# A change to a kernel

A Trainium2 kernel in raw Bass. Each change is traced through the code before it is run; then its result is given, and at the end why.

## The inputs

From the reference program:

~~~python
D_MODEL = 1024
BATCH = 1
SEQ = 128
DEPTH = 1
DEC_BATCH = 1
DEC_SEQ = 1024
PAST_LEN = 256
GRID_W = 64
D_MIX = D_MODEL
POOL_W = D_MIX // 2
POOL_WINDOWS = (2, 4, 8, 16)
N_POOL_GROUPS = 4
POOL_GROUP_DIM = POOL_W // N_POOL_GROUPS
MLSTM_W = D_MIX - POOL_W
MLSTM_HEADS = 4
MLSTM_HEAD_DIM = MLSTM_W // MLSTM_HEADS
QK_CONV_W = 3
CHUNK = 64
D_FF = 2816
N_GATE_COLS = 4 * MLSTM_HEADS
IN_COLS = POOL_W + 4 * MLSTM_W + N_GATE_COLS
ALPHA = (2.0 * DEPTH) ** 0.25
BETA = (8.0 * DEPTH) ** -0.25
LN_EPS = 1e-5
kernel_name = 'hybrid_pool_mlstm_diffusion_step'
_drawn_inputs = setup_inputs
def setup_inputs(seed: int = 0) -> dict:
    key = jax.random.key(seed)
    ks = jax.random.split(key, 26)
    f32 = jnp.float32
    def nrm(k, shape, s):
        return jax.random.normal(k, shape, f32) * s
    H, DH = MLSTM_HEADS, MLSTM_HEAD_DIM
    gate_base = jnp.array([0.0, 3.0, 0.0, 3.0], f32)[None, :, None]
    return {
        'x_prompt': nrm(ks[0], (BATCH, SEQ, D_MODEL), 1.0),
        'x_sample': nrm(ks[1], (DEC_BATCH, DEC_SEQ, D_MODEL), 1.0),
        'c': nrm(ks[2], (DEC_BATCH, D_MODEL), 1.0),
        'state_C': nrm(ks[3], (DEC_BATCH, DEPTH, 2, H, DH, DH), DH ** -0.5),
        'state_n': nrm(ks[4], (DEC_BATCH, DEPTH, 2, H, DH), 0.5),
        'state_m': nrm(ks[5], (DEC_BATCH, DEPTH, 2, H), 1.0),
        'c_ctx': nrm(ks[6], (D_MODEL,), 1.0),
        'w_ada': nrm(ks[7], (DEPTH, D_MODEL, 6 * D_MODEL), D_MODEL ** -0.5),
        'b_ada': nrm(ks[8], (DEPTH, 6 * D_MODEL), 0.02),
        'w_in': nrm(ks[9], (DEPTH, D_MODEL, IN_COLS), D_MODEL ** -0.5),
        'b_gates': (gate_base + nrm(ks[10], (DEPTH, 4, H), 0.5)).reshape(DEPTH, N_GATE_COLS),
        'w_qk_conv': nrm(ks[11], (DEPTH, QK_CONV_W, 2 * MLSTM_W), QK_CONV_W ** -0.5),
        'hn_g': 1.0 + nrm(ks[12], (DEPTH, MLSTM_W), 0.05),
        'w_pool': nrm(ks[13], (DEPTH, N_POOL_GROUPS, POOL_GROUP_DIM, POOL_GROUP_DIM), POOL_GROUP_DIM ** -0.5),
        'pool_scale': 1.0 + nrm(ks[14], (DEPTH, POOL_W), 0.05),
        'w_out': nrm(ks[15], (DEPTH, D_MIX, D_MODEL), BETA * D_MIX ** -0.5),
        'ln1_g': 1.0 + nrm(ks[16], (DEPTH, D_MODEL), 0.05),
        'ln1_b': nrm(ks[17], (DEPTH, D_MODEL), 0.02),
        'w_up': nrm(ks[18], (DEPTH, D_MODEL, 2 * D_FF), D_MODEL ** -0.5),
        'w_dw': nrm(ks[19], (DEPTH, 3, 3, D_FF), 1.0 / 3.0),
        'b_dw': nrm(ks[20], (DEPTH, D_FF), 0.02),
        'w_down': nrm(ks[21], (DEPTH, D_FF, D_MODEL), BETA * D_FF ** -0.5),
        'ln2_g': 1.0 + nrm(ks[22], (DEPTH, D_MODEL), 0.05),
        'ln2_b': nrm(ks[23], (DEPTH, D_MODEL), 0.02),
    }
def setup_inputs(seed=0):
    import zlib
    import numpy as np
    out = dict(_drawn_inputs(seed))
    spreads = {}
    factors = {'state_C': 8.0,
     'state_n': 8.0,
     'state_m': 8.0,
     'hn_g': 8.0,
     'pool_scale': 4.685,
     'ln1_b': 2.748,
     'b_dw': 8.0,
     'ln2_b': 2.913}
    for name, (base, spread) in spreads.items():
        noise = np.random.default_rng([zlib.crc32(name.encode()), seed]).standard_normal(out[name].shape)
        drawn = base * np.exp(spread * noise) if base else spread * noise
        out[name] = __import__('jax').numpy.asarray(drawn.astype(out[name].dtype))
    for name, factor in factors.items():
        out[name] = (out[name] * factor).astype(out[name].dtype)
    return out
~~~

## The kernel

This version passes the check below. Parts that the changes do not touch are left out, as marked.

~~~python
import concourse.bass as bass
from concourse import mybir
import numpy as np
from contextlib import ExitStack
F32 = mybir.dt.float32
F32R = mybir.dt.float32r
ALU = mybir.AluOpType
ACT = mybir.ActivationFunctionType
P = 128
DM = 1024
KT = DM // P
LAT, CTX = 1024, 128
T = LAT + CTX
NT = T // P
LT = NT - 1
# ... lines 16 to 18 left out
H = 4
# ... lines 20 to 28 left out
RAWN = 4
NPROJ = 16
N_ACT_TAP = 6
U_LO = 28
U_C = 2 * NPROJ
U_OUT = U_C + 2 * H
U_UP = U_OUT + NG * KT * 2
# ... lines 36 to 40 left out
V_C, V_CC, V_BADA, V_HN, V_PS, V_CONV, V_BDW, NV = 0, 8, 16, 64, 68, 72, 96, 118
# ... lines 42 to 63 left out
GATE_JOBS = {(4, 2): "gT", (6, 1): "grow", (8, 0): "mcol", (9, 2): "tok"}
# ... lines 65 to 70 left out
assert ada_done(2 * NPROJ) == N_ADA2 * KT
ADA_COLS = {min(n for n in range(3, 2 * NPROJ) if ada_done(n) >= KT * (j + 1)) + 2: j for j in range(N_ADA2)}
# ... lines 73 to 77 left out
def layer(nc, x_prompt, x_sample, c, state_C, state_n, state_m, c_ctx, w_ada, b_ada, w_in, b_gates,
          w_qk_conv, hn_g, w_pool, pool_scale, w_out, ln1_g, ln1_b, w_up, w_dw, b_dw, w_down,
          ln2_g, ln2_b, inv_count, y_prompt, y_sample, new_C, new_n, new_m, scan_rows, gate_rows, pool_out, x1_rows):
    with ExitStack() as stack, nc.allow_non_contiguous_dma(reason="normaliser column of the state, stabiliser rows"):
# ... lines 82 to 90 left out
        raw = place("raw", [P, RAWN, UC])
# ... lines 92 to 143 left out
        tok = place("tok", [P, 3, P])
# ... lines 145 to 154 left out
        kw = place("kw", [P, 2, H, P])
# ... lines 156 to 213 left out
        ps = stack.enter_context(nc.psum_tensor("ps", [P, 8, 512], F32))
        raw_in = [sem(f"raw_in{b}") for b in range(RAWN)]
# ... lines 216 to 241 left out
        pe_s, p_ready, pe_kt, kw_ready = ([sem(f"{n}{d}") for d in both] for n in ("pe_s", "p_ready", "pe_kt", "kw_ready"))
        pe_num, num_used, pe_u, u_used = ([sem(f"{n}{d}") for d in both] for n in ("pe_num", "num_used", "pe_u", "u_used"))
# ... lines 244 to 270 left out
        def x_rows(x_s, x_p, t):
            return x_s[0, t * P:(t + 1) * P, :] if t < LT else x_p[0, :, :]
        def who(t):
            return int(t >= LT)
# ... lines 275 to 282 left out
        def scan_chunks(s):
            return (s, LT - 1 - s) if s < LT else (LT, LT)
        def row0(d, ck):
            return DIR * d + ck
        def rows_of(d, ck):
            return slice(row0(d, ck), row0(d, ck) + NT * (H - 1) + 1, NT)
        NSTEP = NT
# ... lines 290 to 294 left out
        def lo_ready(n):
            pool_mix, pool_up, dve_down = U_OUT - U_LO, (U_OUT + U_UP) // 2 - U_LO, (U_UP - U_OUT) // 2 + U_LO
            if n < U_LO:
                return wlo_dve, n + 1
            if n < U_OUT:
                return wlo_pool, n - U_LO + 1
            if n < U_UP:
                return (wlo_pool, pool_mix + (n - U_OUT) // 2 + 1) if n % 2 else (wlo_dve, U_LO + (n - U_OUT) // 2 + 1)
# ... lines 303 to 313 left out
        def wait_raw_free(eng, n):
            if n >= RAWN:
                wait_lo(eng, n - RAWN)
        def h_bank(ck):
            return 5 if ck < LT else 7
        def raw_wait(eng, n):
            eng.wait_ge(raw_in[n % RAWN], 16 * (n // RAWN + 1))
        final = [(s, ck) for s in range(LT // 2, LT) for ck in scan_chunks(s)] + [(LT, LT)]
        block = stack.enter_context(nc.Block())
        @block.sync
        def _(sp):
# ... lines 325 to 336 left out
            def load_proj(n):
                wait_raw_free(sp, n)
                tile, half = proj_unit(n)
                col = proj_col(tile)
                sp.dma_start(raw[:, n % RAWN, :].rearrange("p (k n) -> p k n", k=KH),
                             proj_v[:, half * KH:(half + 1) * KH, col:col + P]
                             ).then_inc(raw_in[n % RAWN], 16)
# ... lines 344 to 347 left out
            load_proj(0)
            load_proj(1)
            for i in range(3, N_LOAD1):
                load_ada1(i)
            load_proj(2)
            load_proj(3)
# ... lines 354 to 369 left out
                sp.dma_start(pool_out[0, :, g, grp(r)], pohi[:, :].bitcast(F32)).then_inc(pohi_out, 16)
                sp.wait_ge(polo_ready, po_n + 1)
                sp.dma_start(pool_out[1, :, g, grp(r)], polo[:, :].bitcast(F32)).then_inc(polo_out, 16)
                po_n += 1
            pairs = 0
            for n in range(2 * NPROJ):
                if n + RAWN < U_OUT:
                    load_proj(n + RAWN)
                if n >= 23:
                    spill_pool()
                while pairs < N_ADA2 * KT // 2 and 2 * (pairs - 1) <= (0, 0, 2, 4, ADA_FIRST)[min(n, 4)] + ada_done(n - 1) - ADA_FIRST:
                    blk, pair = 4 + pairs // 4, pairs % 4
                    if pairs >= 2:
                        sp.wait_ge(ada_used, pairs - 1)
                    sp.dma_start(adaw[:, pairs % 2, :, :], ada_v[:, 2 * pair:2 * pair + 2, blk * AC:(blk + 1) * AC]
                                 ).then_inc(ada_in[pairs % 2], 16)
                    pairs += 1
                if n == 12:
                    sp.wait_ge(exps_ready, 1)
                    sp.dma_start(scan_rows[0], nM[:, :]).then_inc(rows_out, 16)
                    sp.dma_start(scan_rows[1], ai[:, :]).then_inc(rows_out, 16)
                    for d in both:
                        sp.dma_start(new_m[0, 0, d].rearrange("(h a) -> h a", a=1),
                                     gcol[rows_of(d, LT), 3:4]).then_inc(state_out, 16)
            def scan_load(s):
                for d in both:
                    if s >= 2:
                        sp.wait_ge(pe_num[d], 2 * (s - 1))
                    sp.dma_start(Dm[:, s % 2, d, :, :], scan_rows[0, rows_of(d, scan_chunks(s)[d]), :].partition_broadcast(P)
                                 ).then_inc(dm_in[s % 2][d], 16)
                if s < LT:
                    for d in both:
                        if s >= 1:
                            sp.wait_ge(pe_num[d], 2 * s)
                        sp.dma_start(Qa[:, d, :, :], scan_rows[1, rows_of(d, scan_chunks(s)[d]), :].partition_broadcast(P)
                                     ).then_inc(qa_in[d], 16)
            while po_n < 11:
                spill_pool()
            sp.wait_ge(rows_out, 32)
            sp.wait_ge(pe_ada, N_ADA1 + N_ADA2)
            sp.wait_ge(tok_ready, 1)
            sp.wait_ge(pool_y, 4)
            scan_load(0)
            for d in both:
                sp.dma_start(Cs[:, d, :, 0:P], state_C[0, 0, d].rearrange("h k v -> k h v")).then_inc(cs_in, 16)
                sp.dma_start(Cs[:, d, :, P:P + 1],
                             state_n[0, 0, d].rearrange("h (k a) -> k h a", a=1)).then_inc(cs_in, 16)
            while po_n < 12:
# ... lines 418 to 436 stand in the diff
                sp.dma_start(new_n[0, 0, d].rearrange("h (k a) -> k h a", a=1), Cs[:, d, :, P:P + 1]).then_inc(state_out, 16)
            def load_x(t):
                if t >= 4:
                    sp.wait_ge(y_out[t % 4], 16 * (t // 4))
                    sp.wait_ge(tb_ready, t - 3)
                sp.dma_start(yt[:, t % 4, :], x_rows(x_sample, x_prompt, t)).then_inc(y_in[t % 4], 16)
            def store_x1(t):
                sp.wait_ge(x1_ready, t + 1)
                sp.dma_start(x1_rows[t], yt[:, t % 4, :]).then_inc(y_out[t % 4], 16)
            for n in range(U_OUT + RAWN, U_UP):
                g, r = divmod(n - U_OUT, 2 * KT)
                if n in (U_OUT + 5, U_OUT + 6):
                    for d in both:
                        sp.wait_ge(pe_kt[d], NSTEP)
                        sp.wait_ge(pe_s[d], NSTEP)
                    row, vector = ((0, ln1_g), (1, ln1_b))[n - U_OUT - 5]
                    sp.dma_start(lnrows[:, row, :], vector[0].partition_broadcast(P)).then_inc(ln_in, 16)
                if n == U_OUT + 8:
                    for d in both:
                        sp.wait_ge(pe_u[d], 2 * NSTEP - 2)
                    sp.wait_ge(gate_out, 16)
                    load_gate_rows(sp, grows, 0, grows_in)
                if n == U_OUT + 12:
                    sp.wait_ge(mixlo_ready, NG)
                if U_OUT + 12 <= n < U_OUT + 12 + GT:
                    load_x(n - U_OUT - 12)
                if g >= 1:
                    if r == 2:
                        load_x(GT * g)
                    if r == 12:
                        store_x1(GT * g - 3)
                    if r == 14:
                        load_x(GT * g + 1)
                        store_x1(GT * g - 2)
                if g >= 2 and r == 0:
                    load_x(GT * g - 1)
                    store_x1(GT * (g - 1) - 1)
                load_out(n)
            load_x(NT - 1)
            store_x1(GT * (NG - 1) - 1)
            up_v = w_up[0].rearrange("(k p) n -> p k n", p=P)
            def load_up(i, col):
                for q in range(4):
                    if i is None:
                        wait_raw_free(sp, U_UP + q)
                    else:
                        free, count = lo_ready(U_UP + q)
                        sp.wait_ge(free, 4 * i + (count - RAWN))
# ... lines 485 to 508 left out
            for g in range(NG):
                peeled = 8 if g == 0 else 0
                for r in range(peeled):
                    load_down(r % 4, r // 2 * P, *lo_ready(U_DOWN + r - RAWN))
                for first, last in ((2, 4), (4, 6), (6, 8), (8, FT // 2)) if g == 0 else ((0, 5), (5, 6), (6, 8), (8, FT // 2)):
                    with sp.Fori(first, last) as pair:
                        for q in range(4):
                            free, count = lo_ready(U_DOWN + g * GU + 8 + q)
                            load_down(q, pair * (2 * P) + q // 2 * P, free, 4 * pair + (count - 8 - RAWN))
# ... lines 518 to 547 left out
        def _(pe):
# ... lines 549 to 657 left out
            def gate_job(kind):
# ... lines 659 to 662 left out
                elif kind == "grow":
# ... lines 664 to 667 left out
                elif kind == "mcol":
                    pe.wait_ge(mrow_ready, 1)
                    mm(ps[:, 7, 0:1], mrow[0:1, :], one11[0:1, :], start=True, stop=True).then_inc(pe_mcol, 1)
                elif kind == "tok":
# ... lines 672 to 675 left out
            def misc_job(job):
# ... lines 677 to 687 left out
                elif kind == "pool":
# ... lines 689 to 697 left out
            for n in range(4, 2 * NPROJ):
# ... lines 699 to 712 left out
            def o_unit(n, g):
                if g == 0:
                    wait_lo(pe, n)
                    if n % 2 == 0:
                        pe.wait_ge(tile_out, NPROJ - 1 if n == U_C else NPROJ + (n - U_C) // 2)
# ... lines 718 to 728 left out
            def scores(s, d):
                ck = scan_chunks(s)[d]
                if s == 0:
                    pe.wait_ge(silu_done, 2 * H)
                    pe.wait_ge(tile_out, NPROJ)
# ... lines 734 to 739 left out
            def k_transposes(s, d):
                ck = scan_chunks(s)[d]
                if d == 1:
                    pe.wait_ge(kw_ready[0], s + 1)
                elif s >= 1:
                    pe.wait_ge(kw_ready[1], s)
# ... lines 746 to 749 left out
                last.then_inc(pe_kt[d], 1)
            def numerators(s, d):
                ck = scan_chunks(s)[d]
                pe.wait_ge(p_ready[d], s + 1)
                if s < LT:
# ... lines 755 to 759 left out
                    elif s >= 1:
# ... lines 761 to 763 left out
                elif s >= 1:
                    pe.wait_ge(*((u_used[1], 2 * s) if s < LT else (num_used[1], s)))
                for pair in range(2):
                    for hh in range(2):
                        h = 2 * pair + hh
                        out = ps[:, 6 + pair, hh * (P + 1):(hh + 1) * (P + 1)]
                        last = mm(out, Dm[:, s % 2, d, h, :], v1[:, ck, h, :], start=True, stop=(s == LT))
                        if s < LT:
                            last = mm(out, Qa[:, d, h, :], Cs[:, d, h, :], start=False, stop=True)
                    last.then_inc(pe_num[d], 1)
            def updates(s, d):
                ck = scan_chunks(s)[d]
                pe.wait_ge(kw_ready[d], s + 1)
                if d == 0:
                    pe.wait_ge(num_used[1], s + 1)
                else:
                    pe.wait_ge(u_used[0], 2 * s + 2 if s < LT else 2 * s)
                for pair in range(2):
                    for hh in range(2):
                        h = 2 * pair + hh
                        last = mm(ps[:, 6 + pair, hh * (P + 1):(hh + 1) * (P + 1)], kw[:, d, h, :], v1[:, ck, h, :],
                                  start=True, stop=True)
                    last.then_inc(pe_u[d], 1)
            hT = [0]
            def h_transposes(ck):
                pe.wait_ge(hn_ready, hT[0] + 1)
                if ck < LT:
                    if hT[0]:
                        pe.wait_ge(hT_used, hT[0])
                    pe.wait_ge(kw_ready[1], final[hT[0]][0] + 2)
                else:
                    pe.wait_ge(u_used[1], 2 * NSTEP - 2)
# ... lines 796 to 799 left out
            for s in range(NSTEP):
                n = U_C + s + 1
                def slot(g):
                    if n < U_OUT:
# ... lines 804 to 807 left out
                if 1 <= s < LT:
# ... lines 809 to 818 left out
                if s != LT - 1:
# ... lines 820 to 822 left out
            updates(LT, 1)
# ... lines 824 to 834 left out
            pe.wait_ge(tile_out, NPROJ + H)
            pe.wait_ge(p_ready[1], NSTEP)
            pe.wait_ge(kw_ready[1], NSTEP)
            pe.wait_ge(hT_used, LT)
            pe.wait_ge(pool_back, 32)
            for g in range(NG):
                for k in range(KT):
                    for half in range(2):
                        n = U_OUT + (g * KT + k) * 2 + half
# ... lines 844 to 861 left out
                    if g == 0 and k == 1:
                        h_transposes(LT)
# ... lines 864 to 918 left out
            def down_mms(g, i, q_bank, kt_slot, n_slot, start, stop):
                hi_w, lo_w = dslot(n_slot)
                hi_u, lo_u = uslot(kt_slot)
                tok = slice(i * P, (i + 1) * P)
                out = ps[:, down_bank(g, 2 * i + q_bank), :]
                mm(out, hi_u[:, tok], hi_w, start=start, stop=False)
                mm(out, hi_u[:, tok], lo_w, start=False, stop=False)
                return mm(out, lo_u[:, tok], hi_w, start=False, stop=stop)
            for g in range(NG):
# ... lines 928 to 974 left out
                for i in range(GT):
                    very_last = g == NG - 1 and i == GT - 1
                    rs = range(GU - 8, GU)
                    for r in sorted(rs, key=lambda r: r % 2) if very_last else rs:
# ... lines 979 to 985 left out
                        elif i == GT - 1 and not very_last:
# ... lines 987 to 990 left out
        def _(act):
            link = chain(act, act_chain)
            fn = nc.scalar.activation
            def hi(n):
# ... lines 995 to 997 left out
                fn(whi[:, n % 2, :], raw[:, n % RAWN, :], ACT.Copy).then_inc(whi_ready, 1)
# ... lines 999 to 1009 left out
            fn(colv[:, :], ps[:, 7, 0:NV], ACT.Copy).then_inc(cols_ready, 1)
            half = NTAP * FT // 2
            def xT_evac(t):
                act.wait_ge(pe_xT, t + 1)
                fn(xT[:, :, chunk(t)], ps[:, 2 * (t % 3):2 * (t % 3) + 2, :].rearrange("p a (k n) -> p (a k) n", n=P),
                   ACT.Copy).then_inc(xT_out, 1)
            def arow_evac(j):
# ... lines 1017 to 1019 left out
                fn(arow[:, j % 2, :], ps[0:2, 6, :], ACT.Copy).then_inc(arow_ready, 1)
            def x_norm(t):
                act.wait_ge(nmr_ready, t + 1)
                fn(xt[:, t, :], xt[:, t, :], ACT.Identity, scale=rstd[:, t % 4, :], bias=nmr[:, t % 4, :]).then_inc(xn_ready, 1)
            def h1_parts(k):
# ... lines 1025 to 1027 left out
                for w, tok_ in ((0, slice(0, LAT)), (1, slice(LAT, T))):
                    last = fn(xT[:, k, tok_], xT[:, k, tok_], ACT.Identity,
                              scale=ada1p[:, 0, k, w:w + 1], bias=adaT[:, A_SH1 + k, w:w + 1])
                last.then_inc(mod_ready, 1)
                act.wait_ge(mod_ready, k + 1)
                fn(h1hi[:, k, :], xT[:, k, :], ACT.Copy).then_inc(h1hi_ready, 1)
# ... lines 1034 to 1051 left out
            fn(wg2[:, :, 0:NGATE], wgr[:, :, :], ACT.Copy).then_inc(wghi_ready, 1)
            act.wait_ge(pe_rows, 2)
            fn(dwc[:, :].rearrange("p (j n) -> p j n", j=2),
               ps[:, 7, P:3 * P].rearrange("p (j n) -> p j n", j=2)[:, :, 0:half], ACT.Copy).then_inc(cols_ready, 1)
            def po_evac(j):
# ... lines 1057 to 1061 left out
                fn(po[:, :], ps[:, 7, 0:GN], ACT.Copy, scale=colv[:, V_PS + g:V_PS + g + 1]).then_inc(po_ready, 1)
                act.wait_ge(po_ready, j + 1)
                fn(pohi[:, :], po[:, :], ACT.Copy).then_inc(pohi_ready, 1)
# ... lines 1065 to 1067 left out
            def pool_tile_out(tile):
                act.wait_ge(pe_unit, tile + 3)
                b0 = 3 * tile
                fn(qk[:, H + tile, :].rearrange("p (g n) -> p g n", g=NG), ps[:, b0:b0 + 3, 0:GN], ACT.Copy
# ... lines 1072 to 1076 left out
            def v_evac(h, part):
# ... lines 1078 to 1080 left out
                fn(v1[:, c0:c1, h, 0:P], ps[:, 7, 0:(c1 - c0) * P].rearrange("p (c n) -> p c n", n=P), ACT.Copy
                   ).then_inc(v_ready, 1)
            for n in range(4, 2 * NPROJ):
# ... lines 1084 to 1088 left out
                if n == 5:
                    act.wait_ge(f_abs, 1)
                    link(fn(Wr[:, :], lf[:, :], ACT.Exp, scale=-1.0))
                    fn(Wr[:, :], Wr[:, :], ACT.Ln, bias=1.0).then_inc(ln_ready, 1)
                hi(n + 2)
                if n % 2:
                    tile = n // 2
                    act.wait_ge(pe_unit, n + 1)
                    if tile < H:
                        dst = qk[:, H + tile, :]
                    elif tile < 2 * H:
                        dst = qk[:, tile - H, :]
                    else:
                        dst = work[:, tile % 2, :]
                        if tile >= 2 * H + 2:
                            act.wait_ge(conv_done, tile - 2 * H - 1)
                    b0 = 3 * (tile % 2)
                    j = tile - 2 * H
                    if 0 <= j < N_ACT_TAP:
                        if j < H:
                            act.wait_ge(pe_v, 3 * (j + 1))
                        else:
                            act.wait_ge(pe_pool, 3 * (j - H + 1))
                        fn(qk[:, j, :].rearrange("p (g n) -> p g n", g=NG), ps[:, b0:b0 + 3, 0:GN], ACT.Copy,
                           scale=colv[:, V_CONV + KT + j:V_CONV + KT + j + 1])
                    fn(dst.rearrange("p (g n) -> p g n", g=NG), ps[:, b0:b0 + 3, 0:GN], ACT.Copy).then_inc(tile_out, 1)
                    if 2 * H < tile < NPROJ - 1:
                        silu(tile - 2 * H - 1)
                if n == 8:
                    act.wait_ge(exps_in, 1)
                    fn(ai[:, :], nM[:, :], ACT.Exp, bias=gcol[:, 2:3])
                    fn(enm[:, :], enm[:, :], ACT.Exp)
                    fn(gcol[:, 4:5], gcol[:, 4:5], ACT.Exp)
                    fn(Wr[:, :], Ac[:, :], ACT.Exp, bias=gcol[:, 5:6]).then_inc(exps_ready, 1)
            po_evac(9)
            po_evac(10)
            silu(2 * H - 2)
            po_evac(11)
            silu(2 * H - 1)
            act.wait_ge(pe_grows, 1)
            fn(growT[:, :], ps[0:2 * KT, 6, 0:P], ACT.Copy).then_inc(growT_ready, 1)
            def d_exps(s, d):
                ck = scan_chunks(s)[d]
                act.wait_ge(dm_in[s % 2][d], 16 * (s // 2 + 1))
                if s == 0:
                    act.wait_ge(tok_ready, 1)
                for h in range(H):
                    r = row0(d, ck) + NT * h
# ... lines 1137 to 1142 stand in the diff
                act.wait_ge(h_shifted, normed[0] + 1)
                for h in range(H):
                    last = fn(hacc[:, ck, h, :], hacc[:, ck, h, :], ACT.Identity, scale=rsh[:, b, h, :], bias=nmh[:, b, h, :])
                last.then_inc(hn_ready, 1)
                normed[0] += 1
            def h_evac():
                ck = final[fin[0]][1]
                act.wait_ge(pe_hT, fin[0] + 1)
                fn(qk[:, 0:H, chunk(ck)], ps[:, h_bank(ck), :].rearrange("p (h n) -> p h n", h=H), ACT.Copy
                   ).then_inc(hT_used, 1)
                fin[0] += 1
            d_exps(0, 0)
            d_exps(0, 1)
            for s in range(NSTEP):
                n = U_C + s
                if n < U_OUT:
                    if s % 2:
                        act.wait_ge(pe_unit, n + 1)
# ... lines 1161 to 1170 stand in the diff
                    h_norm()
                for _ in done:
                    h_evac()
            h_norm()
            act.wait_ge(tile_out, NPROJ + H)
            for j in range(H):
                last = fn(work[:, j, :], work[:, j, :], ACT.Sigmoid)
            last.then_inc(sig_ready, 1)
            def mix_hi(g):
                act.wait_ge(ml_ready, g + 1)
                fn(mixhi[:, H:2 * H, grp(g)], qk[:, 0:H, grp(g)], ACT.Copy).then_inc(mixhi_ready, 1)
            def modulate2(t, bank):
                act.wait_ge(pe_yT, t + 1)
                if t >= 1:
                    act.wait_ge(h2lo_ready, t)
                w = who(t)
                for k in range(KT):
                    last = fn(hm2[:, k, :], ps[:, bank + k // 4, (k % 4) * P:(k % 4 + 1) * P], ACT.Identity,
                              scale=ada1p[:, 1, k, w:w + 1], bias=adaT[:, A_SH2 + k, w:w + 1])
                last.then_inc(hm2_act, 1)
                act.wait_ge(hm2_act, t + 1)
                fn(h2hi[:, :, chunk(t)], hm2[:, :, :], ACT.Copy).then_inc(h2hi_ready, 1)
            for g in range(NG):
                for k in range(KT):
                    for half in range(2):
                        hi(U_OUT + (g * KT + k) * 2 + half + 2)
                        r = 2 * k + half
                        if g == 0:
                            if r == 2:
                                mix_hi(0)
                            if r == 4:
                                h_evac()
                                mix_hi(1)
                            if r == 7:
                                mix_hi(2)
                    if g >= 1 and k >= 5:
                        modulate2((g - 1) * GT + k - 5, out_bank(g, 2 * GT))
            for i in range(GT):
                modulate2((NG - 1) * GT + i, out_bank(NG - 1, 2 * GT))
            def up_tile(i, first=False, last_tile=False):
                for q in range(4):
                    m = q + 2
                    act.wait_ge(raw_in[m % 4], 16 * i + 16 * (U_UP // 4 + 1 + m // 4))
                    act.wait_ge(pe_unit, 4 * i + (U_UP + q + 1))
                    fn(whi[:, m % 2, :], raw[:, m % 4, :], ACT.Copy).then_inc(whi_ready, 1)
                    if q == 1:
                        g0 = 4 if first else 0
                        if not first:
                            act.wait_ge(conv_ready, i)
                        fn(gs[:, :].rearrange("p (g n) -> p g n", g=NG), ps[:, g0:g0 + 3, 0:GN], ACT.Copy).then_inc(g_out, 1)
# ... lines 1221 to 1229 left out
            fn(growT2[:, :], ps[0:2 * KT, 7, 0:P], ACT.Copy).then_inc(growT_ready, 1)
# ... lines 1231 to 1233 left out
            def down_hi(n, m):
                act.wait_ge(raw_in[m], 16 * (n // RAWN + 1))
                act.wait_ge(pe_unit, max(U_DOWN, n - DRING + 1))
                fn(dslot(n)[0], raw[:, m, :], ACT.Copy).then_inc(whi_ready, 1)
            def us_hi(g, kt, slot):
                fn(uslot(slot)[0], u[:, kt, grp(g)], ACT.Copy).then_inc(ushi_ready, 1)
# ... lines 1240 to 1249 left out
            for g in range(NG):
# ... lines 1251 to 1255 left out
                with act.Fori(1 if g == 0 else 0, 5) as step:
                    for j in range(8):
# ... lines 1258 to 1260 left out
                        fn(dslot(n0 + r)[0], raw[:, r % 4, :], ACT.Copy).then_inc(whi_ready, 1)
                        if r % 2:
                            fn(uslot(kt0 + r // 2)[0], u[:, bass.ds(4 * step + r // 2, 1), grp(g)], ACT.Copy).then_inc(ushi_ready, 1)
        @block.gpsimd
        def _(pool):
# ... lines 1266 to 1283 left out
            for g, win in enumerate(WINDOWS):
# ... lines 1285 to 1336 left out
                link(tt(mid, res, bc(invt[:, g, 0:GRID_H].unsqueeze(2), [P, GRID_H, GRID_W]), ALU.mult))
                link(tt(res, mid, bc(invt[:, g, GRID_H:GRID_H + GRID_W].unsqueeze(1), [P, GRID_H, GRID_W]), ALU.mult))
                link(tt(bctx[:, 8:8 + CTX], ac[:, 8:8 + CTX], invt[:, g, GRID_H + GRID_W:], ALU.mult))
# ... lines 1340 to 1346 left out
            def lo(n):
                pool.wait_ge(whi_ready, n + 1)
                sub_hi(wlo[:, n % 2, :], raw[:, n % RAWN, :], whi[:, n % 2, :]).then_inc(wlo_pool, 1)
            def select(s, d):
# ... lines 1351 to 1355 left out
                if s < LT:
                    ck = scan_chunks(s)[d]
# ... lines 1358 to 1360 left out
                    tt(Qa[:, d, :, :], Qa[:, d, :, :], qk[:, 0:H, chunk(ck)], ALU.mult).then_inc(qa_ready[d], 1)
            for n in range(23, 2 * NPROJ):
# ... lines 1363 to 1371 left out
            for s in range(NSTEP):
                n = U_C + s + 2
                if n < U_OUT or n == U_OUT + 1:
                    lo(n)
                if s == LT - 1:
                    pool.wait_ge(pohi_out, 16 * 12)
                    pool.wait_ge(polo_out, 16 * 12)
                    pool.wait_ge(pe_unit, U_OUT)
# ... lines 1380 to 1388 left out
                if s + 1 < NSTEP:
# ... lines 1390 to 1404 left out
            def gain_mult(buf, t, rows, count):
                pool.wait_ge(lnorm, count)
                tt(buf[:, t % 4, :], buf[:, t % 4, :], rows[:, 0, :], ALU.mult).then_inc(g_mult, 1)
# ... lines 1408 to 1410 left out
            for g in range(NG):
# ... lines 1412 to 1414 left out
                for r in range(2 * KT):
                    n = U_OUT + g * 2 * KT + r + 2
# ... lines 1417 to 1470 left out
        def _(dve):
# ... lines 1472 to 1487 left out
            def normalise(out, buf, slot, ready, count):
                dve.wait_ge(ready, count)
                return tsc(out, buf, mv[:, slot, 0:1], rstd[:, slot, :], ALU.subtract, ALU.mult)
            def neg_mean(t):
# ... lines 1492 to 1494 left out
                stt(nmr[:, t % 4, :], mv[:, t % 4, 0:1], -1.0, rstd[:, t % 4, :], ALU.mult, ALU.mult).then_inc(nmr_ready, 1)
# ... lines 1496 to 1512 left out
            def lo(n):
                dve.wait_ge(whi_ready, n + 1)
                tt(wlo[:, n % 2, :], raw[:, n % RAWN, :], whi[:, n % 2, :].bitcast(F32), ALU.subtract).then_inc(wlo_dve, 1)
# ... lines 1516 to 1518 left out
            def ada1_acc(i):
                if i % KH == 0:
                    dve.wait_ge(ada1_in[4 + i // KH], 16)
                for w, v0 in enumerate((V_C, V_CC)):
                    src, s_col, out = adaw1[:, 4 + i // KH, i % KH, :], colv[:, v0 + i:v0 + i + 1], aacc[:, w, :]
                    if i == 0:
                        last = tsc(out, src, s_col, None, ALU.mult)
                    else:
                        last = stt(out, src, s_col, out, ALU.mult, ALU.add)
# ... lines 1528 to 1571 left out
            def gate_chain1():
# ... lines 1573 to 1575 left out
                stt(lf[:, :], fr[:, :], -1.0, fr[:, :], ALU.mult, ALU.max).then_inc(f_abs, 1)
            def gate_chain2():
# ... lines 1578 to 1580 left out
                v.tensor_tensor_scan(Bc[fw, :], onesr[fw, :], lf[fw, :], 0.0, ALU.mult, ALU.add)
                link(v.tensor_tensor_scan(Bc[bw, ::-1], onesr[bw, :], lf[bw, ::-1], 0.0, ALU.mult, ALU.add))
# ... lines 1583 to 1590 left out
            def gate_chain3():
# ... lines 1592 to 1595 left out
                for d in both:
                    first = 0 if d == 0 else LT - 1
                    link(v.tensor_copy(mrow[:, rows_of(d, first)], m0row[:, d * H:(d + 1) * H]))
                for d in both:
                    for h in range(H):
                        r = row0(d, 0) + NT * h
                        if d == 0:
                            src, dst = slice(r, r + LT - 1), slice(r + 1, r + LT)
                        else:
                            src, dst = slice(r + LT - 1, r, -1), (slice(r + LT - 2, r - 1, -1) if r else slice(LT - 2, None, -1))
# ... lines 1606 to 1608 left out
            def gate_chain4():
                dve.wait_ge(pe_mcol, 1)
                link(v.tensor_copy(gcol[:, 2:3], ps[:, 7, 0:1]))
                tsc(nM[:, :], CM[:, :], gcol[:, 2:3], -1.0, ALU.max, ALU.mult)
# ... lines 1613 to 1617 left out
            def gate_chain5():
                dve.wait_ge(pe_tok, 1)
                v.tensor_copy(tok[:, 0, :], ps[:, 7, 0:P])
                tsc(tok[:, 1, :], ps[:, 7, P:2 * P], QK_SCALE, None, ALU.mult)
                v.tensor_copy(tok[:, 2, :], ps[:, 7, 2 * P:3 * P])
# ... lines 1623 to 1625 left out
            def conv(j):
# ... lines 1627 to 1634 left out
                if j >= N_ACT_TAP:
                    link(tsc(dst, src, w[1], None, ALU.mult))
                for a in (0, 2):
                    for t0, t1 in ((0, LAT), (LAT, T)):
                        o, i_ = (slice(t0 + 1, t1), slice(t0, t1 - 1)) if a == 0 else (slice(t0, t1 - 1), slice(t0 + 1, t1))
                        last = stt(dst[:, o], src[:, i_], w[a], dst[:, o], ALU.mult, ALU.add)
# ... lines 1641 to 1643 left out
            def ada_unit(u):
# ... lines 1645 to 1650 left out
                for w, v0 in enumerate((V_C, V_CC)):
                    src, s_col, out = adaw[:, pair % 2, u % 2, :], colv[:, v0 + kk:v0 + kk + 1], aacc[:, w, :]
                    if kk == 0:
                        last = tsc(out, src, s_col, None, ALU.mult)
                    else:
                        last = stt(out, src, s_col, out, ALU.mult, ALU.add)
                if u % 2:
                    last.then_inc(ada_used, 1)
                    dve.wait_ge(ada_used, pair + 1)
                else:
                    link(last)
            h1_lo(5)
            ada_unit(0)
            h1_lo(6)
            ada_unit(1)
            h1_lo(7)
            ada_unit(2)
            ada_unit(3)
            lo(4)
            graw_evac(0)
            lo(5)
            ada_unit(4)
            graw_evac(1)
            ada_unit(5)
            graw_evac(2)
            gate_inputs()
            ada_unit(6)
            ada_unit(7)
            for n in range(4, 2 * NPROJ):
                if n == 5:
                    gate_chain1()
                if n == 7:
                    gate_chain3()
                if n == 10:
                    gate_chain5()
                if n == 5:
                    gate_chain2()
                if n + 2 < U_LO:
                    lo(n + 2)
                if n == 8:
                    gate_chain4()
                for unit in range(ada_done(n - 1), ada_done(n)):
                    ada_unit(unit)
                if n % 2 == 0 and n // 2 > 2 * H:
                    conv(n // 2 - 1 - 2 * H)
            dve.wait_ge(pe_ada, N_ADA1 + N_ADA2)
            link(ada_evac(6, A_G1, A_G2))
            tsc(ada1p[:, 1, :, :], adaT[:, A_SC2:A_SC2 + KT, :], 1.0, None, ALU.add).then_inc(ada_b, 1)
            conv(2 * H - 1)
            dve.wait_ge(tok_ready, 1)
            def head_cols(table, d, ck, shape):
                return bc(table[:, rows_of(d, ck)].unsqueeze(2), shape)
            def p_make(s, d):
                dve.wait_ge(pe_s[d], s + 1)
# ... lines 1705 to 1717 stand in the diff
                dve.wait_ge(pe_num[d], 2 * s + 2)
                acc4 = ps[:, 6:8, 0:2 * (P + 1)].rearrange("p a (h n) -> p a h n", h=2)
                rd = rden[:, :, :].rearrange("p (a h) n -> p a h n", a=2)
                den, num = acc4[:, :, :, P:P + 1], acc4[:, :, :, 0:P]
                em = tok[:, 2, rows_of(d, ck)].rearrange("p (a h n) -> p a h n", a=2, n=1)
                link(stt(rd, den, -1.0, em, ALU.mult, ALU.max))
                link(tt(rd, rd, den, ALU.max))
                link(v.reciprocal(rden[:, :, :], rden[:, :, :]))
                rb = bc(rd, [P, 2, 2, P])
                if ck not in seen:
                    seen.add(ck)
                    out = hacc[:, ck, :, :].rearrange("p (a h) n -> p a h n", a=2)
                    tt(out, num, rb, ALU.mult).then_inc(num_used[d], 1)
                    dve.wait_ge(num_used[d], s + 1)
                else:
                    tmp = tmph[:, :, :].rearrange("p (a h) n -> p a h n", a=2)
                    tt(tmp, num, rb, ALU.mult).then_inc(num_used[d], 1)
                    dve.wait_ge(num_used[d], s + 1)
                    link(tt(hacc[:, ck, :, :], hacc[:, ck, :, :], tmph[:, :, :], ALU.add))
            def u_add(s, d):
                ck = scan_chunks(s)[d]
                for pair in range(2):
                    dve.wait_ge(pe_u[d], (2 * s if s < LT else 2 * s - 2) + pair + 1)
                    for hh in range(2):
                        h = 2 * pair + hh
                        add = ps[:, 6 + pair, hh * (P + 1):(hh + 1) * (P + 1)]
                        r = row0(d, ck) + NT * h
                        if s < LT:
                            last = stt(Cs[:, d, h, :], Cs[:, d, h, :], decb[:, r:r + 1], add, ALU.mult, ALU.add)
                        else:
                            last = v.tensor_copy(Cs[:, d, h, :], add)
                    last.then_inc(u_used[d], 1)
            fin = [0, 0]
            def h_stats():
                ck = final[fin[0]][1]
                b = fin[0] % 2
                for h in range(H):
                    last = v.bn_stats(sth[:, b, h, :], hacc[:, ck, h, :])
                link(last)
                for h in range(H):
                    last = v.bn_aggr(mvh[:, b, h, :], sth[:, b, h, :])
                link(last)
                tsc(mvh[:, b, :, 1:2], mvh[:, b, :, 1:2], EPS, None, ALU.add).then_inc(hvar_ready, 1)
                fin[0] += 1
            def h_shift():
                b = fin[1] % 2
                dve.wait_ge(hrstd_ready, fin[1] + 1)
                if fin[1] >= 2:
                    dve.wait_ge(hn_ready, fin[1] - 1)
                stt(nmh[:, b, :, :], mvh[:, b, :, 0:1], -1.0, rsh[:, b, :, :], ALU.mult, ALU.mult).then_inc(h_shifted, 1)
                fin[1] += 1
            dve.wait_ge(cs_in, 64)
            for s in range(NSTEP):
                if s == LT:
# ... lines 1772 to 1781 stand in the diff
                num_evac(s, 1)
                if s < LT - 1 or s == LT:
                    u_add(s, 0)
                for _ in [ck for at, ck in final if at == s]:
                    h_stats()
            u_add(LT, 1)
            h_shift()
            def ml(g):
                dve.wait_ge(sig_ready, 1)
                dve.wait_ge(hT_used, LT if g < NG - 1 else NT)
                for h in range(H):
                    last = stt(qk[:, h, grp(g)], qk[:, h, grp(g)], colv[:, V_HN + h:V_HN + h + 1], work[:, h, grp(g)],
                               ALU.mult, ALU.mult)
                last.then_inc(ml_ready, 1)
            nst = [0]
            def residual(t, buf, tmp, rows, out_sem, out_count, used, before):
                g, i = t // GT, t % GT
                dve.wait_ge(y_in[t % 4], 16 * (t // 4 + 1 + before * times(t % 4)))
                for half in range(2):
                    dve.wait_ge(out_sem, out_count(g, i, half))
                    cols = slice(half * 512, (half + 1) * 512)
                    tt(tmp[:, cols], ps[:, (down_bank if before else out_bank)(g, 2 * i + half), :], rows[:, who(t), cols], ALU.mult).then_inc(used, 1)
                dve.wait_ge(used, 2 * (t + 1))
                link(stt(buf[:, t % 4, :], buf[:, t % 4, :], ALPHA, tmp[:, :], ALU.mult, ALU.add))
            def ln_stats(buf):
                slot = nst[0] % 4
                for b in range(2):
                    ins = v.bn_stats(stats[:, slot, 6 * b:6 * b + 6], buf[:, b * 512:(b + 1) * 512])
                link(ins)
                link(v.bn_aggr(mv[:, slot, :], stats[:, slot, :]))
                tsc(mv[:, slot, 1:2], mv[:, slot, 1:2], EPS, None, ALU.add).then_inc(var_ready, 1)
                nst[0] += 1
            def ln_norm(out, buf, j):
                return normalise(out, buf, j % 4, rstd_ready, NT + j + 1)
            dve.wait_ge(ada_b, 1)
            def res1(t):
                if t >= 1:
                    dve.wait_ge(pe_yT, t // GT * GT)
                residual(t, yt, tb, grows, pe_unit, lambda g, i, half: U_OUT + (g + 1) * KT * 2, out_used, 0)
            def norm1(t):
                ln_norm(yt[:, t % 4, :], yt[:, t % 4, :], 2 * GT * (t // GT) + t % GT).then_inc(lnorm, 1)
            def stats2(t):
                dve.wait_ge(x1_ready, t + 1)
                ln_stats(yt[:, t % 4, :])
            def norm2(t):
                if t >= 1:
                    dve.wait_ge(pe_yT, t)
                ln_norm(tb[:, :], yt[:, t % 4, :], 2 * GT * (t // GT) + GT + t % GT).then_inc(tb_ready, 1)
# ... lines 1830 to 1832 left out
            def gain_both(buf, t, rows, count, done):
                dve.wait_ge(lnorm, count)
                link(tt(buf[:, t % 4, :], buf[:, t % 4, :], rows[:, 0, :], ALU.mult))
                tt(buf[:, t % 4, :], buf[:, t % 4, :], rows[:, 1, :], ALU.add).then_inc(done, 1)
            for g in range(NG):
# ... lines 1838 to 1846 left out
                for r in range(2 * KT):
                    n = U_OUT + g * 2 * KT + r + 2
# ... lines 1849 to 1899 left out
            def up_tile(i, blk=None):
# ... lines 1901 to 1903 left out
                if blk is not None:
# ... lines 1905 to 1909 left out
                    for w in both:
                        out = aacc2[:, blk, w, :]
                        last = stt(out, adaw2[:, :], cpair[:, w:w + 1], out, ALU.mult, ALU.add)
# ... lines 1913 to 1916 left out
                step(tsc(acc[:, :], gs[:, :], taps[:, 4:5], None, ALU.mult), 2)
                for m, (dy, dx) in enumerate(others):
                    tap = 3 * (dy + 1) + dx + 1
                    (ro, ri), (co, ci) = shifted(GRID_H, dy), shifted(GRID_W, dx)
                    step(stt(lat3[1][:, ro, co], lat3[0][:, ri, ci], taps[:, tap:tap + 1], lat3[1][:, ro, co],
                             ALU.mult, ALU.add), 3 + m)
                for dx in (-1, 1):
                    co, ci = shifted(CTX, dx)
                    ins = stt(acc[:, LAT:T][:, co], gs[:, LAT:T][:, ci], taps[:, 4 + dx:5 + dx], acc[:, LAT:T][:, co],
                              ALU.mult, ALU.add)
# ... lines 1927 to 1932 left out
                tt(u[:, bass.ds(i, 1), :].rearrange("p a (g n) -> p (a g) n", g=NG),
                   acc[:, :].rearrange("p (g n) -> p g n", g=NG), ps[:, 3:6, 0:GN], ALU.mult).then_inc(u_ready, 1)
# ... lines 1935 to 1947 left out
            def res2(t, halves=1):
                bank, wide = down_bank(t // GT, 2 * (t % GT)), DM // halves
                dve.wait_ge(y_in[t % 4], 16 * (t // 4 + 1 + times(t % 4)))
                for half in range(halves):
# ... lines 1952 to 1954 left out
                    elif g < NG - 1:
# ... lines 1956 to 1960 left out
                    tt(zb[:, cols], src, grows2[:, who(t), cols], ALU.mult).then_inc(down_used, 1)
                    dve.wait_ge(down_used, t + 1 + half)
                    link(stt(zt[:, t % 4, cols], zt[:, t % 4, cols], ALPHA, zb[:, cols], ALU.mult, ALU.add))
# ... lines 1964 to 1969 left out
            def gain3(t, halves=1):
                slot, wide = (2 * NT + t) % 4, DM // halves
                dve.wait_ge(rstd_ready, 3 * NT + t + 1)
                for half in range(halves):
                    z = zt[:, t % 4, half * wide:(half + 1) * wide]
                    cols = slice(half * wide, (half + 1) * wide)
                    link(stt(z, z, mv[:, slot, 0:1], lnrows2[:, 0, cols], ALU.subtract, ALU.mult))
                    stt(z, z, rstd[:, slot, :], lnrows2[:, 1, cols], ALU.mult, ALU.add).then_inc(z_ready, 1)
# ... lines 1978 to 2060 left out
~~~

## The check

Each version is built for the chip and then run in the instruction-level simulator with its race detector on. The run must end, and the outputs must be finite and agree with the reference within bounds. A version can fail by a data race, a semaphore race, a deadlock, NaN or inf, wrong values, a read of memory that it has not written, or a refusal by the build. The simulator fills memory that was never written with NaN and refuses most reads of bytes that still belong to an earlier tile.

## Change 1, to the kernel above

~~~diff
--- before.py
+++ after.py
@@ -418,19 +418,20 @@
                 spill_pool()
             sp.wait_ge(growT_ready, 1)
             sp.dma_start(gate_rows[0], growT[:, :]).then_inc(gate_out, 16)
-            for s in range(NSTEP):
-                if s + 1 < NSTEP:
-                    scan_load(s + 1)
-                if 2 * NPROJ + s + RAWN < U_OUT:
-                    load_proj(2 * NPROJ + s + RAWN)
             def load_out(n):
                 wait_raw_free(sp, n)
                 j = n - U_OUT
                 k, half = (j // 2) % KT, j % 2
                 sp.dma_start(raw[:, n % RAWN, :], w_out[0, k * P:(k + 1) * P, half * UC:(half + 1) * UC]
                              ).then_inc(raw_in[n % RAWN], 16)
-            for n in range(U_OUT, U_OUT + RAWN):
-                load_out(n)
+            for s in range(NSTEP):
+                if s + 1 < NSTEP:
+                    scan_load(s + 1)
+                n = 2 * NPROJ + s + RAWN
+                if n < U_OUT:
+                    load_proj(n)
+                elif n < U_OUT + RAWN:
+                    load_out(n)
             for d in both:
                 sp.wait_ge(u_used[d], 2 * NSTEP - 2)
                 sp.dma_start(new_C[0, 0, d].rearrange("h k v -> k h v"), Cs[:, d, :, 0:P]).then_inc(state_out, 16)
@@ -1137,6 +1138,15 @@
                     D = Dm[:, s % 2, d, h, :]
                     last = fn(D, D, ACT.Exp, bias=tok[:, 0, r:r + 1])
                 last.then_inc(d_exp[d], 1)
+            def kw_make(s, d):
+                ck = scan_chunks(s)[d]
+                act.wait_ge(pe_kt[d], s + 1)
+                if s >= 1:
+                    act.wait_ge(pe_u[d], 2 * s if s < LT else 2 * s - 2)
+                for h in range(H):
+                    r = row0(d, ck) + NT * h
+                    last = fn(kw[:, d, h, :], ps[:, 5, h * P:(h + 1) * P], ACT.Copy, scale=tok[:, 1, r:r + 1])
+                last.then_inc(kw_ready[d], 1)
             fin, normed = [0], [0]
             def h_norm():
                 ck, b = final[normed[0]][1], normed[0] % 2
@@ -1161,10 +1171,12 @@
                         fn(work[:, s // 2, :].rearrange("p (g n) -> p g n", g=NG), ps[:, 0:3, 0:GN], ACT.Copy).then_inc(tile_out, 1)
                     hi(n + 2)
                 done = [ck for at, ck in final if at == s - 1]
+                kw_make(s, 0)
                 if s + 1 < NSTEP:
                     d_exps(s + 1, 0)
                 for _ in done[:1]:
                     h_norm()
+                kw_make(s, 1)
                 if s + 1 < NSTEP:
                     d_exps(s + 1, 1)
                 for _ in done[1:]:
@@ -1705,13 +1717,6 @@
                 dve.wait_ge(d_sel[d], s + 1)
                 D = Dm[:, s % 2, d, :, :].rearrange("p h n -> p (h n)")
                 stt(D, ps[:, 3 + d, :], QK_SCALE, D, ALU.mult, ALU.mult).then_inc(p_ready[d], 1)
-            def kw_make(s, d):
-                ck = scan_chunks(s)[d]
-                dve.wait_ge(pe_kt[d], s + 1)
-                if s >= 1:
-                    dve.wait_ge(pe_u[d], 2 * s if s < LT else 2 * s - 2)
-                tt(kw[:, d, :, :], ps[:, 5, :].rearrange("p (h n) -> p h n", h=H),
-                   head_cols(tok[:, 1, :], d, ck, [P, H, P]), ALU.mult).then_inc(kw_ready[d], 1)
             seen = set()
             def num_evac(s, d):
                 ck = scan_chunks(s)[d]
@@ -1772,10 +1777,8 @@
                     lo(U_OUT)
                 p_make(s, 0)
                 p_make(s, 1)
-                kw_make(s, 0)
                 if 1 <= s < LT:
                     u_add(s - 1, 1)
-                kw_make(s, 1)
                 num_evac(s, 0)
                 for _ in [ck for at, ck in final if at == s - 1]:
                     h_shift()
~~~

### Trace

1. The hunks in order.
 - SP: `load_out` is defined earlier. Units 40..43 are now loaded inside the scan loop, not after it (`raw` slots 0..3, `raw_in`, waits through `wait_lo`).
 - ACT: a new `kw_make` reads PSUM bank 5 and `tok[:, 1]`, writes `kw`, waits on `pe_kt` and `pe_u`, and increments `kw_ready`.
 - ACT loop: `kw_make(s, 0)` goes before `d_exps(s + 1, 0)`, and `kw_make(s, 1)` after the first `h_norm`.
 - DVE: `kw_make` and its two calls are removed.

2. SP indices. U_C=32, U_OUT=40, RAWN=4, NSTEP=9. `n = 2 * NPROJ + s + RAWN` gives 36..39 for s=0..3, which go to `load_proj`. It gives 40..43 for s=4..7, which go to `load_out`. At s=8, n=44 fails `n < U_OUT + RAWN`. Each unit is loaded once in the old order, and the later loop starts at 44, so `raw_wait` counts such as 16*11 for unit 40 still hold.

3. Can unit 40 overwrite slot 0 while unit 36 is being read? `wait_raw_free` waits for lo(36), which is `wlo_pool` at 36-28+1 = 9. Pool's `lo` first waits for `whi_ready` 37, so ACT's `hi` read has finished too. Unit 43 likewise waits for lo(39). The old code used the same waits, and the wait itself closes the hazard.

4. Can SP now block before a scan load that it must issue? At s=4 it waits for lo(36), which Pool does at its s=2 (n=34+s). That needs hi(36), issued by ACT at s=2 as `hi(n + 2)`, and unit 36, loaded by SP at s=0. At s=7 the wait is lo(39), from Pool s=5 and ACT s=5, and `scan_load(8)` is already issued. Every dependency is on an earlier step.

5. Why the move matters to ACT: at s=6 its `hi(40)`, and at s=7 its `hi(41)`, wait for those loads and come before `kw_make` of the same step. Formerly unit 40 followed every scan load, including `scan_load(7)` with `pe_num` 14. Now unit 40 follows `scan_load(5)` (`pe_num` 10, step 4 finished) and unit 41 follows `scan_load(6)` (`pe_num` 12, step 5). Neither needs ACT step 6 or 7, so no cycle forms.

6. Operands of the new instruction. ACT may read PSUM and write SBUF, and the Trainium skill on ScalarE allows scale as a `[128,1]` pointer operand. The input is `ps[:, 5, h * P:(h + 1) * P]`, 128 columns of bank 5; the output `kw[:, d, h, :]` is also 128 wide. `tok[:, 1, r:r + 1]` is one column, with r = `row0(d, ck) + NT * h`, the same column that `rows_of(d, ck)` selected for head h. `po_evac` already uses `ACT.Copy` with a pointer scale. Four instructions cover the four heads, and only the last increments. ACT is strict FIFO, so that count covers all four.

7. Is `tok` written before ACT reads it? DVE writes it in `gate_chain5`. `d_exps(0, 0)` makes ACT wait for `tok_ready` 1, ahead of every `kw_make`. The scale was folded in by `QK_SCALE` there, so the value is unchanged.

8. Write-after-read on `kw`. At s=1 the wait is `pe_u[d]` ≥ 2, so both pairs of `updates(0, d)` are done. At s=7 it is 14, after step 6. At s=8 it is 2*8-2 = 14, correct because PE skips the update at s=7 (`if s != LT - 1`). `kw` of step 7 is overwritten by the same engine, and `k_transposes(8, ...)` waits for the earlier `kw_ready`. That overwrite is ordered.

9. Bank 5. `k_transposes(s, 1)` waits for `kw_ready[0]` s+1, and the next step's d=0 transposes wait for `kw_ready[1]`. `h_transposes` waits for `kw_ready[1]` at final+2, and after the scan PE waits for `kw_ready[1]` NSTEP and `hT_used`. All of these count completions of the ACT reads, so PE cannot write during one. `h_evac` reads bank 5 on ACT too. DVE no longer touches the bank.

10. What else did the old DVE program order supply through `kw_ready`? Formerly it implied `p_make(s)` and, for d=1, `u_add(s - 1, 1)`. For banks 6 and 7, `updates(s, 0)` waits for `num_used[1]` s+1 and `updates(s, 1)` for `u_used[0]` 2s+2; the numerators have a `u_used[1]` 2s wait. Banks 3 and 4 are covered by `p_ready` in the numerators. Lines 734 to 739 of `scores` are left out, so an early `scores` cannot be examined, but nothing printed relies on the lost implication.

11. Deadlock at a middle step, s=5. ACT runs `kw_make(5, 0)` (`pe_kt[0]` 6, `pe_u[0]` 10), then `d_exps(6, 0)`, whose Dm load needs `pe_num` 10 from step 4. Then `h_norm` waits for `h_shifted`. Could that need `kw_make(5, 1)`, which stands behind it? `h_shift` follows `num_evac(5, 0)`, which needs `numerators(5, 0)`: `p_ready` 6 and `u_used[1]` 10, fed by `updates(4, 1)` with `kw_ready[1]` 5. All are from step 4 or earlier, or from the d=0 side. `updates(5, 1)` cannot precede them, since it needs `u_used[0]` 12. Then `kw_make(5, 1)` runs, which releases `h_transposes` (`kw_ready[1]` ≥ 6), and `h_evac` comes last on ACT. No cycle.

12. Ends of the loop. At s=0 there is no `pe_u` wait and `done` is empty. At s=8, `hi` and `d_exps` are skipped; `kw_make(8, 0)`, `h_norm`, `kw_make(8, 1)`, `h_norm` and two `h_evac` run in the same pattern. `updates(LT, 1)` gets `kw_ready[1]` 9. The last `h_norm` needs chunk 8 statistics, which do not depend on later ACT work.

13. First write of `kw`: does an earlier tenant of that space remain in use? `place` addresses are left out. ACT's write follows `silu(2H-1)`, hence DVE's `conv(2H-1)`, and follows `dm_in`, which SP issues after `rows_out`, `pe_ada` and `pool_y`. Only the `d_sel` and `cs_in` orderings are lost, and no printed line shows a tenant needing them. For later reuse, `grows` loads wait for `pe_u` 16, hence all `kw_ready` and all `tok[:, 1]` reads.

14. DVE neighbours after removal: `p_make(s, 1)` is followed by `u_add(s - 1, 1)`, which has its own `pe_u[1]` 2s wait, then by `num_evac` with its `pe_num` wait. The removed waits covered only bank 5 and `kw`.

15. Forecast: the riskiest new access is ACT's read of bank 5 between two PE writers, closed by the `kw_ready` waits in `k_transposes` and `h_transposes`. The riskiest wait is `hi(40)` ahead of `kw_make(6, 0)`, closed by moving `load_out` into the scan loop. A pass is expected, with residual doubt from unseen PE order and placement.

Verdict before the run: it passes the check (chance of passing: 82 in 100).

### Result

The version passed the check.

## Why change 1 passed

A near version deadlocked:

~~~text
DeadlockException: Deadlock detected!
simulate(): machine quiescent with 23 timeline(s) still parked — deadlock:
  core 0 I-3612: parked on SemWait { wait: SyncWait { sync_type: semaphore, id: 196, ant_name: Some("kw_ready0"), wait_mode: sem_ge_imm, wait_value: Some(7), wait_reg: None }, receive_overhead_ns: 29 }
  core 0 I-423: parked on SemWait { wait: SyncWait { sync_type: semaphore, id: 198, ant_name: Some("pe_num0"), wait_mode: sem_ge_imm, wait_value: Some(14), wait_reg: None }, receive_overhead_ns: 0 }
[cut]
~~~

From that version to this one:

~~~diff
--- before.py
+++ after.py
@@ -419,9 +419,4 @@
             sp.wait_ge(growT_ready, 1)
             sp.dma_start(gate_rows[0], growT[:, :]).then_inc(gate_out, 16)
-            for s in range(NSTEP):
-                if s + 1 < NSTEP:
-                    scan_load(s + 1)
-                if 2 * NPROJ + s + RAWN < U_OUT:
-                    load_proj(2 * NPROJ + s + RAWN)
             def load_out(n):
                 wait_raw_free(sp, n)
@@ -430,6 +425,12 @@
                 sp.dma_start(raw[:, n % RAWN, :], w_out[0, k * P:(k + 1) * P, half * UC:(half + 1) * UC]
                              ).then_inc(raw_in[n % RAWN], 16)
-            for n in range(U_OUT, U_OUT + RAWN):
-                load_out(n)
+            for s in range(NSTEP):
+                if s + 1 < NSTEP:
+                    scan_load(s + 1)
+                n = 2 * NPROJ + s + RAWN
+                if n < U_OUT:
+                    load_proj(n)
+                elif n < U_OUT + RAWN:
+                    load_out(n)
             for d in both:
                 sp.wait_ge(u_used[d], 2 * NSTEP - 2)
~~~

The place most likely to break is the ring of SP, ACT and PE at s=6. ACT issues `hi(n + 2)` with n=38, so unit 40 must be loaded before `kw_make(6, 0)` can run on that in-order queue (the wait inside `hi` is left out; `raw_wait` prints the count).

The near version issued `load_out(40)` only after the whole scan loop. Its message fits this. SP is likely parked in `scan_load(7)`, at the `Qa` wait `pe_num[d], 2 * s`, which is `pe_num0` 14. That needs `numerators(6, 0)`. PE is parked on `kw_ready0` 7, likely in `k_transposes(6, 1)`, and ACT cannot supply it behind `hi(40)`. SP would load unit 40 only after passing the wait for 14, so the ring closes.

In this version `elif n < U_OUT + RAWN: load_out(n)` issues unit 40 at s=4, after `scan_load(5)`, whose highest wait is `pe_num` 10. Unit 41 follows `scan_load(6)`, highest wait 12. ACT's `hi(40)` at s=6 and `hi(41)` at s=7 therefore need only earlier steps.

The deciding rule comes from the code: a load that an in-order queue needs must not sit behind a wait which that queue's later work satisfies. In the kernel before the change, `kw_make` stood on DVE, so ACT's wait in `hi(40)` did not hold back `kw_ready0` 7.

The trace in hindsight. Step 5 decided it; its counts 10, 12 and 14 recount correctly, and the near run confirms the hazard it names.

Step 9 says "DVE no longer touches the bank"; the printed DVE `up_tile` still reads `ps[:, 3:6, 0:GN]`, which includes bank 5. It holds only for the printed scan code.

Step 13 says "Only the d_sel and cs_in orderings are lost"; the removed position also stood behind `dve.wait_ge(pe_s[d], s + 1)`, and the PE order that might keep it is unprinted.

Steps 10, 11 and 13 rest partly on left-out lines: `scores`, the PE loop order, `silu`, placement. The pass settles those doubts for the simulator only; the chip was not run.

To carry over. When work that feeds a semaphore moves to another in-order queue, check every earlier wait on that queue, and confirm that the loads it needs are not issued behind a wait that the moved work itself satisfies.
